# Two-deep buffering for the squared tiles of the input norm and the final norm, with the input norm's squares moved into the recurrence/attention buffer

A Trainium2 kernel in raw Bass, reviewed for correctness before it was run.

## The reference

~~~python
import jax
import jax.numpy as jnp
from jax import lax
import numpy as np
D_MODEL = 1024
BATCH = 1
SEQ = 2048
DEPTH = 2
DEC_BATCH = 8
DEC_SEQ = 4
PAST_LEN = 4096
PAGE_SIZE = 128
N_MIXERS = 2
N_A = (DEPTH + 1) // 2
N_B = DEPTH // 2
D_PLE = 256
EPS = 1e-6
D_RNN = D_MODEL
N_LRU_BLOCKS = 8
LRU_BLOCK = D_RNN // N_LRU_BLOCKS
CONV_W = 4
LRU_C = 8.0
HEAD_DIM = 64
N_HEADS = D_MODEL // HEAD_DIM
N_KV = N_HEADS // 4
GROUP = N_HEADS // N_KV
Q_W = N_HEADS * HEAD_DIM
KV_W = N_KV * HEAD_DIM
D_ATT = Q_W
WINDOW = 128
BLOCK = 128
ALIBI_MAX = 8.0
NEG_INF = -1e30
kernel_name = 'hybrid_rglru_swa_sink_decoder_step'
def _rmsnorm(x, g):
    xf = x.astype(jnp.float32)
    xf = xf * lax.rsqrt(jnp.mean(xf * xf, axis=-1, keepdims=True) + EPS)
    return (xf * g.astype(jnp.float32)).astype(x.dtype)
def _alibi_slopes():
    return jnp.exp2(-ALIBI_MAX * jnp.arange(1, N_HEADS + 1, dtype=jnp.float32) / N_HEADS)
def _causal_conv(x, prev, w, b):
    T = x.shape[1]
    xp = jnp.concatenate([prev.astype(x.dtype), x], axis=1)
    y = b
    for k in range(CONV_W):
        y = y + xp[:, k:k + T] * w[k]
    return y, xp[:, -(CONV_W - 1):]
def _block_diag(x, w, b):
    xb = x.reshape(x.shape[:-1] + (N_LRU_BLOCKS, LRU_BLOCK))
    return jnp.einsum('...nc,ncd->...nd', xb, w).reshape(x.shape) + b
def _rg_lru(xc, h0, wr, br, wi, bi, lam):
    xf = xc.astype(jnp.float32)
    r = jax.nn.sigmoid(_block_diag(xf, wr.astype(jnp.float32), br.astype(jnp.float32)))
    i = jax.nn.sigmoid(_block_diag(xf, wi.astype(jnp.float32), bi.astype(jnp.float32)))
    log_a = -LRU_C * r * jax.nn.softplus(-lam.astype(jnp.float32))
    a = jnp.exp(log_a)
    b = jnp.sqrt(-jnp.expm1(2.0 * log_a)) * (i * xf)
    b = b.at[:, 0].add(a[:, 0] * h0.astype(jnp.float32))
    def combine(left, right):
        return left[0] * right[0], right[0] * left[1] + right[1]
    _, h = lax.associative_scan(combine, (a, b), axis=1)
    return h, h[:, -1]
def _mixer_a(u, h0, conv_prev, w_in, cw, cb, wr, br, wi, bi, lam, w_out):
    xg = u @ w_in
    xb, gate = xg[..., :D_RNN], xg[..., D_RNN:]
    xc, conv_new = _causal_conv(xb, conv_prev, cw, cb)
    h, h_last = _rg_lru(xc, h0, wr, br, wi, bi, lam)
    y = (h.astype(u.dtype) * jax.nn.silu(gate)) @ w_out
    return y, h_last, conv_new
def _sink_attention(q, k, v, dist, valid, sinks, slopes):
    s = jnp.einsum('...qkgd,...skd->...kgqs', q.astype(jnp.float32), k.astype(jnp.float32)) * (HEAD_DIM ** -0.5)
    s = s - slopes[:, :, None, None] * dist.astype(jnp.float32)
    s = jnp.where(valid, s, NEG_INF)
    sink_col = jnp.broadcast_to(sinks.astype(jnp.float32)[:, :, None, None], s.shape[:-1] + (1,))
    p = jax.nn.softmax(jnp.concatenate([s, sink_col], axis=-1), axis=-1)[..., :-1]
    return jnp.einsum('...kgqs,...skd->...qkgd', p, v.astype(jnp.float32))
def _mixer_b(u, kbuf, vbuf, w_in, sinks, w_out):
    Bn, T, _ = u.shape
    proj = u @ w_in
    q = proj[..., :Q_W].reshape(Bn, T, N_KV, GROUP, HEAD_DIM)
    k = proj[..., Q_W:Q_W + KV_W].reshape(Bn, T, N_KV, HEAD_DIM)
    v = proj[..., Q_W + KV_W:Q_W + 2 * KV_W].reshape(Bn, T, N_KV, HEAD_DIM)
    gate = proj[..., Q_W + 2 * KV_W:]
    sink = sinks.reshape(N_KV, GROUP)
    slopes = _alibi_slopes().reshape(N_KV, GROUP)
    if kbuf is None:
        nb = T // BLOCK
        qb = q.reshape(Bn, nb, BLOCK, N_KV, GROUP, HEAD_DIM)
        kb = k.reshape(Bn, nb, BLOCK, N_KV, HEAD_DIM)
        vb = v.reshape(Bn, nb, BLOCK, N_KV, HEAD_DIM)
        def band(xb):
            prev = jnp.concatenate([jnp.zeros_like(xb[:, :1]), xb[:, :-1]], axis=1)
            return jnp.concatenate([prev, xb], axis=2)
        qi = jnp.arange(BLOCK)[:, None]
        si = jnp.arange(2 * BLOCK)[None, :]
        dist = BLOCK + qi - si
        blk = jnp.arange(nb)[:, None, None]
        valid = (dist >= 0) & (dist < WINDOW) & ((blk - 1) * BLOCK + si >= 0)
        o = _sink_attention(qb, band(kb), band(vb), dist, valid[:, None, None], sink, slopes)
        new_k, new_v = k[:, -WINDOW:], v[:, -WINDOW:]
    else:
        W = kbuf.shape[1]
        k_all = jnp.concatenate([kbuf.astype(k.dtype), k], axis=1)
        v_all = jnp.concatenate([vbuf.astype(v.dtype), v], axis=1)
        qi = jnp.arange(T)[:, None]
        si = jnp.arange(W + T)[None, :]
        dist = W + qi - si
        valid = (dist >= 0) & (dist < WINDOW)
        o = _sink_attention(q, k_all, v_all, dist, valid, sink, slopes)
        new_k, new_v = k_all[:, -WINDOW:], v_all[:, -WINDOW:]
    o = o.reshape(Bn, T, Q_W).astype(u.dtype)
    return (o * jax.nn.silu(gate)) @ w_out, new_k, new_v
def _trunk(x, p, lru_h, conv_st, kc, vc, weights):
    (norm_g, final_norm_g, ple_norm_g, w_ple_gate, w_ple_proj, w_in_a, conv_w_a, conv_b_a,
     w_rgate, b_rgate, w_igate, b_igate, lru_lambda, w_out_a, w_in_b, sinks, w_out_b) = weights
    Bn = x.shape[0]
    new_h, new_conv, new_k, new_v = [], [], [], []
    h = x
    for i in range(DEPTH):
        j = i // N_MIXERS
        u = _rmsnorm(h, norm_g[i])
        if i % N_MIXERS == 0:
            h0 = jnp.zeros((Bn, D_RNN), jnp.float32) if lru_h is None else lru_h[j]
            cprev = jnp.zeros((Bn, CONV_W - 1, D_RNN), x.dtype) if conv_st is None else conv_st[j]
            y, hl, cn = _mixer_a(u, h0, cprev, w_in_a[j], conv_w_a[j], conv_b_a[j], w_rgate[j], b_rgate[j],
                                 w_igate[j], b_igate[j], lru_lambda[j], w_out_a[j])
            new_h.append(hl)
            new_conv.append(cn)
        else:
            y, nk, nv = _mixer_b(u, None if kc is None else kc[j], None if vc is None else vc[j],
                                 w_in_b[j], sinks[j], w_out_b[j])
            new_k.append(nk)
            new_v.append(nv)
        h = h + y
        gate = jax.nn.sigmoid((_rmsnorm(h, ple_norm_g[i]) @ w_ple_gate[i]).astype(jnp.float32)).astype(h.dtype)
        h = h + gate * (p[i] @ w_ple_proj[i])
    return (_rmsnorm(h, final_norm_g), jnp.stack(new_h), jnp.stack(new_conv), jnp.stack(new_k), jnp.stack(new_v))
def setup_inputs(seed: int = 0) -> dict:
    key = jax.random.key(seed)
    ks = jax.random.split(key, 26)
    def nrm(k, shape, scale):
        return jax.random.normal(k, shape, jnp.float32) * scale
    a0 = jax.random.uniform(ks[20], (N_A, D_RNN), jnp.float32, 0.9, 0.999)
    s0 = a0 ** (1.0 / LRU_C)
    return {
        'x_prompt': nrm(ks[0], (BATCH, SEQ, D_MODEL), 1.0),
        'x_sample': nrm(ks[1], (DEC_BATCH, DEC_SEQ, D_MODEL), 1.0),
        'p_prompt': nrm(ks[2], (DEPTH, BATCH, SEQ, D_PLE), 1.0),
        'p_sample': nrm(ks[3], (DEPTH, DEC_BATCH, DEC_SEQ, D_PLE), 1.0),
        'state_lru_h': nrm(ks[4], (N_A, DEC_BATCH, D_RNN), 0.5),
        'state_conv': nrm(ks[5], (N_A, DEC_BATCH, CONV_W - 1, D_RNN), 1.0),
        'cache_k': nrm(ks[6], (N_B, DEC_BATCH, WINDOW, N_KV, HEAD_DIM), 1.0),
        'cache_v': nrm(ks[7], (N_B, DEC_BATCH, WINDOW, N_KV, HEAD_DIM), 1.0),
        'norm_g': 1.0 + nrm(ks[8], (DEPTH, D_MODEL), 0.02),
        'final_norm_g': 1.0 + nrm(ks[9], (D_MODEL,), 0.02),
        'ple_norm_g': 1.0 + nrm(ks[10], (DEPTH, D_MODEL), 0.02),
        'w_ple_gate': nrm(ks[11], (DEPTH, D_MODEL, D_MODEL), D_MODEL ** -0.5),
        'w_ple_proj': nrm(ks[12], (DEPTH, D_PLE, D_MODEL), D_PLE ** -0.5),
        'w_in_a': nrm(ks[13], (N_A, D_MODEL, 2 * D_RNN), D_MODEL ** -0.5),
        'conv_w_a': nrm(ks[14], (N_A, CONV_W, D_RNN), CONV_W ** -0.5),
        'conv_b_a': nrm(ks[15], (N_A, D_RNN), 0.01),
        'w_rgate': nrm(ks[16], (N_A, N_LRU_BLOCKS, LRU_BLOCK, LRU_BLOCK), LRU_BLOCK ** -0.5),
        'b_rgate': nrm(ks[17], (N_A, D_RNN), 0.01),
        'w_igate': nrm(ks[18], (N_A, N_LRU_BLOCKS, LRU_BLOCK, LRU_BLOCK), LRU_BLOCK ** -0.5),
        'b_igate': nrm(ks[19], (N_A, D_RNN), 0.01),
        'lru_lambda': jnp.log(s0) - jnp.log1p(-s0),
        'w_out_a': nrm(ks[21], (N_A, D_RNN, D_MODEL), D_RNN ** -0.5),
        'w_in_b': nrm(ks[22], (N_B, D_MODEL, Q_W + 2 * KV_W + D_ATT), D_MODEL ** -0.5),
        'sinks': nrm(ks[23], (N_B, N_HEADS), 0.5),
        'w_out_b': nrm(ks[24], (N_B, D_ATT, D_MODEL), D_ATT ** -0.5),
    }
def reference(x_prompt, x_sample, p_prompt, p_sample, state_lru_h, state_conv, cache_k, cache_v,
              norm_g, final_norm_g, ple_norm_g, w_ple_gate, w_ple_proj, w_in_a, conv_w_a, conv_b_a,
              w_rgate, b_rgate, w_igate, b_igate, lru_lambda, w_out_a, w_in_b, sinks, w_out_b):
    weights = (norm_g, final_norm_g, ple_norm_g, w_ple_gate, w_ple_proj, w_in_a, conv_w_a, conv_b_a,
               w_rgate, b_rgate, w_igate, b_igate, lru_lambda, w_out_a, w_in_b, sinks, w_out_b)
    y_prompt, h_p, conv_p, k_p, v_p = _trunk(x_prompt, p_prompt, None, None, None, None, weights)
    y_sample, h_s, conv_s, k_s, v_s = _trunk(x_sample, p_sample, state_lru_h, state_conv, cache_k, cache_v, weights)
    return (y_prompt, y_sample, h_p, conv_p, k_p, v_p, h_s, conv_s, k_s, v_s)
_drawn_inputs = setup_inputs
def setup_inputs(seed=0):
    import zlib
    import numpy as np
    out = dict(_drawn_inputs(seed))
    spreads = {}
    factors = {'final_norm_g': 8.11, 'ple_norm_g': 29.313, 'b_rgate': 8.0, 'b_igate': 8.0, 'sinks': 7.054}
    for name, (base, spread) in spreads.items():
        noise = np.random.default_rng([zlib.crc32(name.encode()), seed]).standard_normal(out[name].shape)
        drawn = base * np.exp(spread * noise) if base else spread * noise
        out[name] = jnp.asarray(drawn.astype(out[name].dtype))
    for name, factor in factors.items():
        out[name] = (out[name] * factor).astype(out[name].dtype)
    return out
~~~

## The kernel before

This version passed the check below.

Parts that the change does not touch are left out, as marked.

~~~python
from contextlib import ExitStack
import concourse.bass as bass
from concourse import mybir
F32 = mybir.dt.float32
F32R = mybir.dt.float32r
ALU = mybir.AluOpType
ACT = mybir.ActivationFunctionType
AX_X = mybir.AxisListType.X
D = 1024
KT = D // 128
SEQ = 2048
GROUPS = 4
TP = SEQ // GROUPS
NSEQ, ST = 8, 4
SG = NSEQ // GROUPS
TS = SG * ST
T = TP + TS
C = T // 2
TB = C - TS
TAPS = 4
PREV = TAPS - 1
SEG = PREV + ST
PAD = 2
FLAT = TP + PAD + SG * SEG
XBW = FLAT + PREV
S0 = TP + PAD
NH, HD, NKV = 16, 64, 4
WIN = 128
BLK = 128
NB = TP // BLK
NU = NB * NKV
SW = WIN + ST
EPS = 1e-6
MASKED = 1e33
ORDER = [("X", 0), ("X", 1), ("X", 2)]
# ... lines 36 to 54 left out
NBLK = len(ORDER)
AT = {b: c for c, b in enumerate(ORDER)}
RING, STAGE = 4, 2
AHEAD = RING - 1
assert NBLK % RING == 0 and NBLK % STAGE == 0
FILL = (KT - 2) * KT // NU
WHOLE = {max(0, -(-KT * (j - 1) // FILL) - 1): j for j in range(1, KT)}
RI_BEFORE = {2: 0, 3: 1}
RI_BEFORE.update({2 * n: n for n in range(2, KT)})
PAIR = []
# ... lines 65 to 71 left out
def before_in_pair(c):
    return next(p for p in range(c - 1, c - NBLK - 1, -1) if PAIR[p % NBLK] == PAIR[c])
FREE_HEAD = 4
def is_small(c):
    return ORDER[c % NBLK][0] in "Pp"
def slope(head):
    return 2.0 ** (-8.0 * (head + 1) / NH)
V_G0, V_G1, V_P0, V_P1, V_FIN = 0, 8, 16, 24, 32
V_CW, V_CB, V_BR, V_BI, V_LAM, V_SINK, V_SINKS = 40, 72, 80, 88, 96, 104, 120
NVEC = 124
N_IN0, N_FIN, N_PL0, N_IN1, N_PL1 = range(5)
NORMS = 5
DVE_CHAIN, ACT_CHAIN = 130, 8
class Stage:
    def __init__(self, nc, ctx, name, per, head=0, step=1):
        self.sem = ctx.enter_context(nc.semaphore(name))
        self.per, self.head, self.step = per, head, step
    def at(self, g, n):
        if isinstance(g, tuple):
            g, n = g[0], n + g[1] * self.per
        assert (isinstance(g, int) and g) or self.head + n > 0
        return g * (self.per * self.step) + (self.head + n) * self.step
def build(nc, A):
    ctx = ExitStack()
    with ctx:
        base = 16512
        place = [base]
        def sb_at(name, shape, dt, offset):
            return nc.alloc_sbuf_tensor_at(name, [128] + list(shape), dt, offset=offset)
        def sb(name, shape, dt=F32):
            n = 4
# ... lines 103 to 105 left out
            place[0] += (n + 31) // 32 * 32
            return sb_at(name, shape, dt, off)
        H = sb("resid", [KT, T])
        a_at = place[0]
# ... lines 110 to 113 left out
        Q = sb_at("q", [KT, T], F32, a_at)
        LR = sb("lru_or_o", [4, FLAT])
# ... lines 116 to 118 left out
        KS = sb_at("ks", [2, SG, SW], F32, p_at)
        KSX = sb_at("ks_swapped", [2, SG, SW], F32, p_at + 4 * 2 * SG * SW)
        VS = sb_at("vs", [SG, NKV * HD], F32, p_at + 8 * 2 * SG * SW)
        VN = sb_at("vs_new", [SG, NKV * HD], F32, p_at + 8 * 2 * SG * SW + 4 * SG * NKV * HD)
        assert 8 * 2 * SG * SW + 8 * SG * NKV * HD <= 16 * T
        WH = sb("w_hi", [RING, KT, 128], F32R)
        WL = sb("w_lo", [RING, KT, 128], F32R)
        WS = sb("w_stage", [STAGE, KT, 128])
        WRI = sb("w_ri", [2 * KT, 128])
        K = sb("k", [2, BLK + TP])
        KX = sb("k_swapped", [2, BLK + TP])
        V = sb("v", [1 + NB, NKV * HD])
        t_at = place[0]
        XB = sb("conv_in", [2, XBW])
        XC = sb("conv_out", [2, FLAT])
        TR = sb("gate_r", [FLAT])
        AA = sb("decay", [FLAT])
        TH = sb("decay_th", [FLAT])
        TI = sb("gate_i", [FLAT])
        SC = sb_at("scores", [3, 4, 2 * BLK], F32, t_at)
        PT = sb_at("probs_t", [2, 4 * BLK], F32, t_at + 12288)
        VT = sb_at("v_t", [2, T], F32, t_at)
        PS_ = sb_at("p_stage", [2, T], F32, t_at)
        XS = sb_at("x_stage", [2, T], F32, t_at + 8 * T)
        assert 16384 <= place[0] - t_at and 16 * T <= place[0] - t_at
        GH = sb("gate_half", [2, T])
        TG = sb("gate_tanh", [3, T])
        R = sb("inv_rms", [T])
        RN = sb("inv_rms_in0", [T])
        SQ = sb("square", [2, T])
        ACC = sb("square_sum", [T])
        ACCN = sb("square_sum_in0", [T])
        DIST = sb("dist", [2 * BLK])
        DIST0 = sb("dist_first", [2 * BLK])
        TBS = sb("bias_s", [2, SG * SW])
        IDN = sb("identity", [128])
        ONE = sb("ones", [128])
        VEC = sb("vec", [NVEC])
        C1 = sb("lru_c", [2, KT])
        EPT = sb("eps", [1])
        QS = sb("qs", [SG, NKV, 32])
        OS = sb("os", [KT, TS])
        HC = sb("h_carry", [KT])
        HST = sb("h_state", [KT, SG])
        HSO = sb("h_state_out", [KT, SG])
        CC = sb("conv_carry", [KT, PREV])
        CST = sb("conv_state", [KT, SG, PREV])
        CSO = sb("conv_state_out", [KT, SG, PREV])
        MX = sb("row_max", [4, 4])
        NM = sb("row_max_neg", [4, 4])
        ES = sb("sink_exp", [4, 4])
        DEN = sb("row_sum", [4, 4])
        SP = sb("softplus_tmp", [6, KT])
        assert place[0] <= nc.sbuf_usable_end, place[0]
        PSUM = ctx.enter_context(nc.psum_tensor("psum", [128, 8, 512], F32))
        def pair(p):
            return PSUM[:, 2 * p:2 * p + 2, 0:C]
        def halves(ap):
            return ap.rearrange("p (a c) -> p a c", a=2)
        def samples(ap):
            return ap.rearrange("p (s t) -> p s t", t=ST)
        def segments(ap):
            return ap.rearrange("p (s w) -> p s w", w=SEG)
        def stage(name, per, head=0, step=1):
            return Stage(nc, ctx, name, per, head, step)
        consts_in = stage("consts_in", 0, step=16)
        memset_done = stage("memset_done", 0)
        dve_setup = stage("dve_setup", 0)
        act_setup = stage("act_setup", 0)
        w_in = [stage(f"w_in{i}", NBLK // STAGE, step=16) for i in range(STAGE)]
        w_hi = stage("w_hi_done", NBLK)
        w_lo = stage("w_lo_done", NBLK)
        proj_done = stage("proj_done", NBLK, head=1)
        proj_free = stage("proj_free", NBLK, head=FREE_HEAD)
        x_in = [stage(f"x_in{i}", KT // 2, step=16) for i in range(2)]
        h_in = stage("h_in", 1, head=1, step=16)
        state_in = stage("state_in", 2, step=16)
        state_out = stage("state_out", 2, step=16)
        p_in = stage("p_in", 2, step=16)
        ks_in = stage("ks_in", 3, step=16)
        kv_out = stage("kv_out", 3, step=16)
        k_swapped = stage("k_swapped_in", 4, step=16)
        y_out = stage("y_out", 1, step=16)
        end_out = stage("end_out", 0, step=16)
        ops = ("in0", "y0", "pl0", "in1", "y1", "pl1")
        hi = {o: stage(o + "_hi", KT) for o in ops}
        lo = {o: stage(o + "_lo", KT) for o in ops}
        p_hi, p_lo = stage("p_hi_done", 2), stage("p_lo_done", 2)
        norms = ("in0", "fin", "pl0", "in1", "pl1")
        squared = {o: stage("sq_" + o, KT) for o in norms}
        added = {o: stage("add_" + o, KT - 1, head=int(o == "fin")) for o in norms}
        ms_done = stage("ms_done", NORMS)
        root_done = stage("root_done", NORMS)
        h_new = {o: stage("h_" + o, KT) for o in ("in1", "fin")}
        y_fin = stage("y_fin", KT)
        xc_done = stage("xc_done", KT)
        ri_done = stage("ri_done", KT)
        ri_read = stage("ri_read", KT)
        decay_done = stage("decay_done", KT)
        q2_done = stage("q2_done", KT)
        q2_root = stage("q2_root", KT)
        lru_done = stage("lru_done", KT)
        tanh_done = stage("tanh_done", 4 * KT)
        y_val = {o: stage(o + "_val", KT) for o in ("y0", "y1")}
        v_turned = stage("v_turned", 2)
        v_ready = stage("v_ready", 2)
        q_ready = stage("q_ready", 1)
        s_done = stage("s_done", NU + 1)
# ... lines 227 to 241 left out
        def _(sp):
# ... lines 243 to 252 left out
            def group_of(ap, g):
                if isinstance(g, int):
                    return ap[g]
                v = ap[bass.ds(g, 1)]
                if len(ap.shape) == 3:
                    return v.rearrange("a p x -> (a p) x")
                if len(ap.shape) == 4:
                    return v.rearrange("a p x y -> (a p) x y")
                return v.rearrange("a p x y z -> (a p) x y z")
            def load_x(g, k, group):
                if k >= 2 or not isinstance(g, int):
# ... lines 264 to 266 left out
            load_x(0, 1, 0)
            for dst, src in ((VEC[:], A["vec"]), (DIST[:], A["dist"][0]), (DIST0[:], A["dist"][1]),
                             (TBS[:], A["bias_s"]), (IDN[:], A["ident"]), (WRI[:], A["w_ri"])):
                sp.dma_start(dst, src).then_inc(consts_in.sem, 16)
            for j in range(STAGE):
                load_weights(0, j)
# ... lines 273 to 299 left out
                    if c == Q1 + 1:
                        sp.wait_ge(proj_free.sem, proj_free.at(g, AT["k", 1] + 1))
                        for a in (0, 64):
                            b = 64 - a
                            sp.dma_start(KX[a:a + 64, :, BLK:], K[b:b + 64, :, BLK:]).then_inc(k_swapped.sem, 16)
                            sp.dma_start(KSX[a:a + 64, :, :, WIN:], KS[b:b + 64, :, :, WIN:]).then_inc(k_swapped.sem, 16)
                    if c == Q1 + 6:
                        sp.wait_ge(ks_in.sem, ks_in.at(g, 3))
                        sp.wait_ge(v_ready.sem, v_ready.at(g, 2))
                        sp.dma_start(group_of(A["ks_out"], g),
                                     KS[:, :, :, ST:]).then_inc(kv_out.sem, 16)
                        vo = group_of(A["vs_out"], g)
                        sp.dma_start(vo[0:WIN - ST], VS[ST:]).then_inc(kv_out.sem, 16)
                        sp.dma_start(vo[WIN - ST:], VN[0:ST]).then_inc(kv_out.sem, 16)
                    if c == O1 + 4:
                        sp.wait_ge(proj_done.sem, proj_done.at(g, O1 + 1))
                        sp.dma_start(PS_[:], group_of(A["p1"], g)).then_inc(p_in.sem, 16)
                    if c == O1 + 5:
                        load_x((g, 1), 0, g + 1)
                        load_x((g, 1), 1, g + 1)
                    if c > Z1 and (c - Z1) % 2 and (c - Z1) // 2 + 2 < KT:
                        load_x((g, 1), (c - Z1) // 2 + 2, g + 1)
            sp.wait_ge(y_fin.sem, y_fin.at(GROUPS, KT))
            sp.dma_start(A["y_out"][GROUPS], H[:]).then_inc(end_out.sem, 16)
            sp.wait_ge(carry_done.sem, carry_done.at(GROUPS, 0))
            sp.dma_start(A["h_out"], HC[:]).then_inc(end_out.sem, 16)
            sp.dma_start(A["conv_out"], CC[:]).then_inc(end_out.sem, 16)
            sp.dma_start(A["k_out"], K[:, :, 0:BLK]).then_inc(end_out.sem, 16)
            sp.dma_start(A["v_out"], V[:, 0, :]).then_inc(end_out.sem, 16)
            sp.wait_ge(end_out.sem, 5 * 16)
            sp.wait_ge(y_out.sem, y_out.at(GROUPS, 0))
            sp.wait_ge(state_out.sem, state_out.at(GROUPS, 0))
            sp.wait_ge(kv_out.sem, kv_out.at(GROUPS, 0))
            for j in range(AHEAD):
                sp.wait_ge(w_in[j % STAGE].sem, w_in[j % STAGE].at(GROUPS, j // STAGE + 1))
        @block.gpsimd
        def _(pool):
            def split_low(g, j):
                n = 2 if is_small(j) else KT
                pool.wait_ge(w_hi.sem, w_hi.at(g, j + 1))
                nc.gpsimd.tensor_tensor(WL[:, j % RING, 0:n, :], WS[:, j % STAGE, 0:n, :],
                                        WH[:, j % RING, 0:n, :].bitcast(F32), ALU.subtract).then_inc(w_lo.sem, 1)
            def add_square(g, o, k):
                acc = ACCN if o == "in0" else ACC
                slot = {"fin": 0, "in0": 1}.get(o, k % 2)
                pool.wait_ge(squared[o].sem, squared[o].at(g, k + 1))
                if k >= 2:
                    pool.wait_ge(added[o].sem, added[o].at(g, k - 1))
                nc.gpsimd.tensor_tensor(acc[:], acc[:], SQ[:, slot, :], ALU.add).then_inc(added[o].sem, 1)
            def y_value(g, o, i, t):
                pool.wait_ge(silu_done.sem, silu_done.at(g, i + 1))
                tg = TG[:, t % 3]
                if o == "y0":
                    nc.gpsimd.tensor_tensor(tg[:, 0:TP], tg[:, 0:TP], LR[:, t % 4, 0:TP], ALU.mult)
                    ins = nc.gpsimd.tensor_tensor(samples(tg[:, TP:T]), samples(tg[:, TP:T]),
                                                  segments(LR[:, t % 4, S0:])[:, :, PREV:], ALU.mult)
                else:
                    pool.wait_ge(o_read.sem, o_read.at(g, 4 * (t // 2) + NB))
                    nc.gpsimd.tensor_tensor(tg[:, 0:TP], tg[:, 0:TP], LR[:, t % 4, 0:TP], ALU.mult)
                    ins = nc.gpsimd.tensor_tensor(tg[:, TP:T], tg[:, TP:T], OS[:, t, :], ALU.mult)
                ins.then_inc(y_val[o].sem, 1)
            def y_low(g, o, t, dst_lo, dst_hi):
                pool.wait_ge(hi[o].sem, hi[o].at(g, t + 1))
                nc.gpsimd.tensor_tensor(dst_lo[:, t, :], TG[:, t % 3, :], dst_hi[:, t, :].bitcast(F32),
                                        ALU.subtract).then_inc(lo[o].sem, 1)
            nc.gpsimd.memset(ONE[:], 1.0).then_inc(memset_done.sem, 1)
            for t in (HC, CC, K, KX, V, QS):
                nc.gpsimd.memset(t[:], 0.0).then_inc(memset_done.sem, 1)
            nc.gpsimd.memset(ACC[:], 0.0).then_inc(added["fin"].sem, 1)
            nc.gpsimd.memset(EPT[:], EPS).then_inc(memset_done.sem, 1)
            for j in range(STAGE):
                split_low(0, j)
            for k in range(1, KT):
                add_square(0, "in0", k)
            for j in range(STAGE, AHEAD):
                split_low(0, j)
            with pool.Fori(0, GROUPS) as g:
                for c in range(NBLK):
                    kind, m = ORDER[c - 1] if c else ("", 0)
                    if kind == "G":
                        y_value(g, "y0", m, m)
                        split_low(g, c + AHEAD)
                        y_low(g, "y0", m, Blo, Bhi)
                        continue
                    if kind == "g":
                        split_low(g, c + AHEAD)
                        if m in (1, 3, 4, 6):
                            kv = (1, 3, 4, 6).index(m)
                            for t in (2 * kv, 2 * kv + 1):
                                y_value(g, "y1", KT + t, t)
                            for t in (2 * kv, 2 * kv + 1):
                                y_low(g, "y1", t, Alo, Ahi)
                        continue
                    sum_first = m and kind in "Oo" or kind in "Pp"
                    if not kind or not sum_first:
                        split_low(g, c + AHEAD)
                    if m and kind in "Oo":
                        add_square(g, "pl0" if kind == "O" else "pl1", m)
                    if kind == "P" and m > 1:
                        add_square(g, "in1", m - 1)
                    if kind == "P" and m == KT - 1:
                        add_square(g, "in1", m)
                    if kind == "p":
                        if m > 1:
                            add_square(g, "fin", m - 1)
                        if m < KT - 1:
                            add_square((g, 1), "in0", m + 1)
                    if kind and sum_first:
                        split_low(g, c + AHEAD)
                add_square(g, "fin", KT - 2)
                add_square(g, "fin", KT - 1)
        @block.scalar
        def _(act):
            chain = [0]
            def link(g, ins):
                chain[0] += 1
                ins.then_inc(act_chain.sem, 1)
                act.wait_ge(act_chain.sem, act_chain.at(g, chain[0]))
            def split_high(g, j):
                act.wait_ge(w_in[j % STAGE].sem, w_in[j % STAGE].at(g, j // STAGE + 1))
                if not (isinstance(g, int) and j < RING):
                    act.wait_ge(proj_done.sem, proj_done.at(g, j - RING + 1))
                n = 2 if is_small(j) else KT
                nc.scalar.activation(WH[:, j % RING, 0:n, :], WS[:, j % STAGE, 0:n, :], ACT.Copy).then_inc(w_hi.sem, 1)
            def square(g, o, k, src):
                acc = ACCN if o == "in0" else ACC
                slot = {"fin": 0, "in0": 1}.get(o, k % 2)
                back = 1 if o in ("fin", "in0") else 2
                if k > back:
                    act.wait_ge(added[o].sem, added[o].at(g, k - back))
                nc.scalar.activation(acc[:] if k == 0 else SQ[:, slot, :], src, ACT.Square).then_inc(squared[o].sem, 1)
            def scaled_high(g, o, k, dst, src, col):
                nc.scalar.activation(dst, src, ACT.Copy, scale=VEC[:, col:col + 1]).then_inc(hi[o].sem, 1)
            def x_tile(g, k):
                act.wait_ge(x_in[k % 2].sem, x_in[k % 2].at(g, k // 2 + 1))
                square(g, "in0", k, XS[:, k % 2, :])
                scaled_high(g, "in0", k, Ahi[:, k, :], XS[:, k % 2, :], V_G0 + k)
            def root(g, n, banks, dst):
                act.wait_ge(ms_done.sem, ms_done.at(g, n + 1))
                nc.scalar.activation(halves(dst), PSUM[:, banks:banks + 2, 0:C], ACT.Sqrt, scale=1.0 / D,
                                     bias=EPT[:, 0:1]).then_inc(root_done.sem, 1)
            def gate_tanh(g, c, o=None):
                t = ORDER[c][1]
                act.wait_ge(proj_free.sem, proj_free.at(g, c + 1))
                if o and t >= 3:
                    act.wait_ge(lo[o].sem, lo[o].at(g, t - 2))
                nc.scalar.activation(TG[:, t % 3 if o else t % 2, :], GH[:, t % 2, :], ACT.Tanh).then_inc(tanh_done.sem, 1)
            def gates(g, n):
                act.wait_ge(ri_done.sem, ri_done.at(g, n + 1))
                if n:
                    act.wait_ge(lru_done.sem, lru_done.at(g, n))
                hw = FLAT // 2
                two = lambda ap: ap.rearrange("p (a c) -> p a c", a=2)
                nc.scalar.activation(two(TI[:]), PSUM[:, 6:8, 0:hw], ACT.Tanh, scale=0.5,
                                     bias=VEC[:, V_BI + n:V_BI + n + 1])
                nc.scalar.activation(two(TR[:]), PSUM[:, 4:6, 0:hw], ACT.Tanh, scale=0.5,
                                     bias=VEC[:, V_BR + n:V_BR + n + 1]).then_inc(ri_read.sem, 1)
                act.wait_ge(ri_read.sem, ri_read.at(g, n + 1))
                nc.scalar.activation(TH[:], TR[:], ACT.Tanh, scale=C1[:, 1, n:n + 1], bias=C1[:, 1, n:n + 1])
                link(g, nc.scalar.activation(AA[:], TR[:], ACT.Exp, scale=C1[:, 0, n:n + 1], bias=C1[:, 0, n:n + 1]))
                nc.scalar.activation(TR[:], AA[:], ACT.Square).then_inc(decay_done.sem, 1)
            def decay_root(g, n):
                act.wait_ge(q2_done.sem, q2_done.at(g, n + 1))
                nc.scalar.activation(TR[:], TR[:], ACT.Sqrt, scale=0.25).then_inc(q2_root.sem, 1)
            def y_high(g, o, t, dst):
                act.wait_ge(y_val[o].sem, y_val[o].at(g, t + 1))
                nc.scalar.activation(dst[:, t, :], TG[:, t % 3, :], ACT.Copy).then_inc(hi[o].sem, 1)
            def exps(g, ev, sc, width):
                s = ev if ev == 0 else 1 + (ev - 1) % 3
                act.wait_ge(nm_ready.sem, nm_ready.at(g, ev + 1))
                for i in range(4):
                    nc.scalar.activation(sc[:, i, 0:width], sc[:, i, 0:width], ACT.Exp, bias=NM[:, s, i:i + 1],
                                         accum_out=DEN[:, s, i:i + 1])
                nc.scalar.activation(ES[:, s, :], ES[:, s, :], ACT.Exp).then_inc(exp_done.sem, 1)
            act.wait_ge(consts_in.sem, 6 * 16)
            act.wait_ge(dve_setup.sem, 2)
            nc.scalar.activation(SP[:, 1, :], SP[:, 0, :], ACT.Exp, scale=-1.0).then_inc(act_setup.sem, 1)
            act.wait_ge(dve_setup.sem, 3)
            act.wait_ge(memset_done.sem, 8)
            for j in range(STAGE):
                split_high(0, j)
            for k in range(KT):
                x_tile(0, k)
            for j in range(STAGE, AHEAD):
                split_high(0, j)
            with act.Fori(0, GROUPS) as g:
                chain[0] = 0
                for c in range(NBLK):
# ... lines 488 to 502 left out
                    if kind in "Oo":
                        o, V_P, dst = ("pl0", V_P0, Ahi) if kind == "O" else ("pl1", V_P1, Bhi)
                        act.wait_ge(proj_free.sem, proj_free.at(g, c + 1))
                        square(g, o, m, H[:, m, :])
                        scaled_high(g, o, m, dst[:, m, :], H[:, m, :], V_P + m)
                        if m == 6:
                            l = int(kind == "o")
                            act.wait_ge(p_in.sem, p_in.at(g, l + 1))
                            if l:
                                act.wait_ge(kv_out.sem, kv_out.at(g, 3))
                            nc.scalar.activation(Phi[:], PS_[:], ACT.Copy).then_inc(p_hi.sem, 1)
                    if c in (Z0, L1, Z1):
# ... lines 515 to 522 left out
                    if kind == "P":
                        act.wait_ge(h_new["in1"].sem, h_new["in1"].at(g, m + 1))
                        square(g, "in1", m, H[:, m, :])
                        scaled_high(g, "in1", m, Bhi[:, m, :], H[:, m, :], V_G1 + m)
                    if kind == "p":
                        act.wait_ge(h_new["fin"].sem, h_new["fin"].at(g, m + 1))
                        square(g, "fin", m, H[:, m, :])
                    if c in (Q1 + 1, Q1 + 2):
                        t = c - Q1 - 1
                        act.wait_ge(v_turned.sem, v_turned.at(g, t + 1))
                        nc.scalar.activation(V[:, 1:, t * 128:(t + 1) * 128],
                                             PSUM[:, 6 + t, :].rearrange("p (b f) -> p b f", f=128), ACT.Copy)
# ... lines 535 to 537 left out
                    if c == G1 - 1:
# ... lines 539 to 542 left out
                        exps(g, 1, SC[:, 0], 2 * BLK)
                        act.wait_ge(t_done.sem, t_done.at(g, 1))
                        nc.scalar.activation(PT[:, 0, :], PSUM[:, 6, :], ACT.Copy)
                        nc.scalar.activation(PT[0:ST, 1, :], PSUM[0:ST, 7, :], ACT.Copy).then_inc(pt_ready.sem, 1)
                        for u in range(NU):
                            kv, b = divmod(u, NB)
                            if u + 1 < NU:
                                exps(g, u + 2, SC[:, (u + 1) % 3], 2 * BLK)
                            act.wait_ge(t_done.sem, t_done.at(g, u + 2))
                            nc.scalar.activation(PT[:], PSUM[:, 6:8, :], ACT.Copy).then_inc(pt_ready.sem, 1)
                            if u in WHOLE:
                                split_high(g, G1 + WHOLE[u] + AHEAD)
                            act.wait_ge(o_done.sem, o_done.at(g, u + 2))
                            s = 2 * (kv % 2)
                            nc.scalar.activation(LR[:, s:s + 2, b * BLK:(b + 1) * BLK],
                                                 PSUM[:, 6, 0:2 * BLK].rearrange("p (j q) -> p j q", j=2),
                                                 ACT.Copy).then_inc(o_read.sem, 1)
# ... lines 560 to 566 left out
                assert chain[0] == ACT_CHAIN, chain[0]
            act.wait_ge(ms_done.sem, ms_done.at(GROUPS, 1))
            nc.scalar.activation(halves(R[:]), PSUM[:, 6:8, 0:C], ACT.Sqrt, scale=1.0 / D,
                                 bias=EPT[:, 0:1]).then_inc(root_done.sem, 1)
        @block.vector
        def _(dve):
# ... lines 573 to 578 left out
            def product(g, c):
                dve.wait_ge(proj_done.sem, proj_done.at(g, c + 1))
            def low(g, o, k, dst_lo, dst_hi, src, col):
                dve.wait_ge(hi[o].sem, hi[o].at(g, k + 1))
                v.scalar_tensor_tensor(dst_lo[:, k, :], src, VEC[:, col:col + 1], dst_hi[:, k, :].bitcast(F32),
                                       ALU.mult, ALU.subtract).then_inc(lo[o].sem, 1)
            def inverse(g, n, dst):
                dve.wait_ge(root_done.sem, root_done.at(g, n + 1))
                link(g, v.reciprocal(dst, dst))
            def conv(g, n, p):
# ... lines 589 to 602 left out
                link(g, v.tensor_scalar(xc, xb[:, 0:FLAT], VEC[:, V_CW + n:V_CW + n + 1],
                                        VEC[:, V_CB + n:V_CB + n + 1], ALU.mult, ALU.add))
                for k in range(1, TAPS):
                    w = V_CW + KT * k + n
                    ins = v.scalar_tensor_tensor(xc, xb[:, k:k + FLAT], VEC[:, w:w + 1], xc, ALU.mult, ALU.add)
                    if k < PREV:
                        link(g, ins)
# ... lines 610 to 613 left out
            def recur(g, n):
                dve.wait_ge(decay_done.sem, decay_done.at(g, n + 1))
                v.scalar_tensor_tensor(TR[:], TR[:], 1.0, TH[:], ALU.add, ALU.mult).then_inc(q2_done.sem, 1)
                dve.wait_ge(xc_done.sem, xc_done.at(g, n + 1))
                v.scalar_tensor_tensor(TI[:], TI[:], 1.0, XC[:, n % 2, :], ALU.add, ALU.mult)
                link(g, v.memset(segments(AA[:, S0:])[:, :, PREV - 1], 0.0))
                dve.wait_ge(q2_root.sem, q2_root.at(g, n + 1))
                link(g, v.tensor_tensor(TI[:], TI[:], TR[:], ALU.mult))
                link(g, v.tensor_copy(segments(TI[:, S0:])[:, :, PREV - 1], HST[:, n]))
                if n >= 4:
                    dve.wait_ge(y_val["y0"].sem, y_val["y0"].at(g, n - 3))
                link(g, v.tensor_tensor_scan(LR[:, n % 4, :], AA[:], TI[:], HC[:, n:n + 1], ALU.mult, ALU.add))
                v.tensor_copy(HSO[:, n], segments(LR[:, n % 4, S0:])[:, :, SEG - 1])
                v.tensor_copy(HC[:, n:n + 1], LR[:, n % 4, TP - 1:TP]).then_inc(lru_done.sem, 1)
            def half_gate(g, c, slot, r):
                product(g, c)
                v.scalar_tensor_tensor(halves(GH[:, slot, :]), pair(PAIR[c]), 0.5, halves(r), ALU.mult,
                                       ALU.mult).then_inc(proj_free.sem, 1)
            def silu(g, i):
                dve.wait_ge(tanh_done.sem, tanh_done.at(g, (i if i < KT else i + KT) + 1))
                tg = TG[:, i % KT % 3, :]
                v.scalar_tensor_tensor(tg, tg, 1.0, GH[:, i % 2, :], ALU.add, ALU.mult)\
                 .then_inc(silu_done.sem, 1)
            def embed(g, c, i, m, o):
                s = m % 2
                dve.wait_ge(tanh_done.sem, tanh_done.at(g, i + 1))
                product(g, c + 1)
                v.scalar_tensor_tensor(halves(GH[:, s, :]), halves(TG[:, s, :]), 1.0, pair(3), ALU.add,
                                       ALU.mult).then_inc(proj_free.sem, 1)
                dve.wait_ge(proj_free.sem, proj_free.at(g, c + 2))
                v.scalar_tensor_tensor(H[:, m, :], GH[:, s, :], 0.5, H[:, m, :], ALU.mult, ALU.add)\
                 .then_inc(h_new[o].sem, 1)
            def final(g, k):
# ... lines 647 to 654 left out
            def scores(g, u):
# ... lines 656 to 658 left out
                for i in range(4):
                    ins = v.scalar_tensor_tensor(sc[:, i, :], DIST[:] if b else DIST0[:],
                                                 -slope(4 * kv + 2 * (i % 2) + i // 2),
                                                 PSUM[:, 4 + i // 2, (i % 2) * 2 * BLK:(i % 2 + 1) * 2 * BLK],
                                                 ALU.mult, ALU.add)
                ins.then_inc(s_read.sem, 1)
                dve.wait_ge(s_read.sem, s_read.at(g, u + 2))
                row_max(g, u + 1, sc, V_SINK + 4 * kv)
            def divide(g, ev, sc, width):
                s = ev if ev == 0 else 1 + (ev - 1) % 3
                dve.wait_ge(exp_done.sem, exp_done.at(g, ev + 1))
                link(g, v.tensor_tensor(DEN[:, s, :], DEN[:, s, :], ES[:, s, :], ALU.add))
                link(g, v.reciprocal(DEN[:, s, :], DEN[:, s, :]))
                for i in range(4):
# ... lines 673 to 687 left out
            y = SP[:, 1, :]
            setup(v.tensor_scalar(SP[:, 2, :], y, 2.0, None, ALU.add))
            setup(v.reciprocal(SP[:, 2, :], SP[:, 2, :]))
            setup(v.tensor_tensor(SP[:, 2, :], SP[:, 2, :], y, ALU.mult))
# ... lines 692 to 694 left out
            for d in (15, 13, 11, 9, 7, 5, 3):
                setup(v.scalar_tensor_tensor(q, q, 1.0 / d, z2, ALU.add, ALU.mult))
            setup(v.scalar_tensor_tensor(q, q, 1.0, z, ALU.add, ALU.mult))
            setup(v.tensor_scalar(SP[:, 5, :], SP[:, 5, :], 0.0, None, ALU.max))
            setup(v.scalar_tensor_tensor(q, q, 2.0, SP[:, 5, :], ALU.mult, ALU.add))
            setup(v.tensor_scalar(C1[:, 0, :], q, -4.0, None, ALU.mult))
            setup(v.tensor_scalar(C1[:, 1, :], q, 4.0, None, ALU.mult))
# ... lines 702 to 705 left out
            with dve.Fori(0, GROUPS) as g:
# ... lines 707 to 709 left out
                for c in range(NBLK):
# ... lines 711 to 726 left out
                    if kind in "Oo":
# ... lines 728 to 730 left out
                        product(g, c)
                        v.tensor_tensor(halves(H[:, m, :]), pair(PAIR[c]), halves(H[:, m, :]), ALU.add)\
                         .then_inc(proj_free.sem, 1)
                        if m:
# ... lines 735 to 740 left out
                    if kind in "Zz":
# ... lines 742 to 747 left out
                        if kind == "z":
                            for k in ((0, 1) if m == 0 else (m + 1,)):
                                if k < KT:
                                    low((g, 1), "in0", k, Alo, Ahi, XS[:, k % 2, :], V_G0 + k)
                        embed(g, c, i, m, "in1" if kind == "Z" else "fin")
                        if m == KT - 1 and kind == "Z":
                            low(g, "in1", m, Blo, Bhi, H[:, m, :], V_G1 + m)
# ... lines 755 to 779 left out
                    if c == G1 - 1:
# ... lines 781 to 783 left out
                        v.tensor_tensor(ss.rearrange("p (a w) -> p a w", a=2), PSUM[:, 4:6, 0:SG * SW], TBS[:],
                                        ALU.add).then_inc(s_read.sem, 1)
                        dve.wait_ge(s_read.sem, s_read.at(g, 1))
                        row_max(g, 0, s4, V_SINKS)
# ... lines 788 to 817 left out
        def _(pe):
            def project(g, c, hi_t, lo_t, ready, k0=0, k1=None):
# ... lines 820 to 832 left out
                if k1 == nk:
                    ins.then_inc(proj_done.sem, 1)
            def mean_square(g, o, acc, roots):
                pe.wait_ge(added[o].sem, added[o].at(g, KT - 1))
                if roots:
                    pe.wait_ge(root_done.sem, root_done.at(g, roots))
                for a in range(2):
                    ins = nc.tensor.matmul(PSUM[:, 4 + a, 0:C], ONE[:], acc[:, a * C:(a + 1) * C], start=True, stop=True)
                ins.then_inc(ms_done.sem, 1)
            def final_sum(g):
                pe.wait_ge(added["fin"].sem, added["fin"].at(g, 0))
                pe.wait_ge(proj_free.sem, proj_free.at(g, 0))
                for a in range(2):
# ... lines 846 to 871 left out
            def key_half(kv, par):
                return kv % 2 == par
            def unit_scores(g, u):
                kv, b = divmod(u, NB)
# ... lines 876 to 1012 left out
def kernel(**inputs):
# ... lines 1014 to 1017 left out
    def by_group(prompt, sample, extra=0):
# ... lines 1019 to 1021 left out
        out[:GROUPS, TP:] = sample.reshape(GROUPS, TS, f)
        return np.ascontiguousarray(out.reshape(-1, T, f // 128, 128).transpose(0, 3, 2, 1))
    def w_block(w, m):
        return w[:, m * 128:(m + 1) * 128].reshape(-1, 128, 128).transpose(1, 0, 2)
    win_a, win_b = i["w_in_a"][0], i["w_in_b"][0]
    take = {"X": (win_a, 0), "G": (win_a, KT), "O": (i["w_out_a"][0], 0), "Z": (i["w_ple_gate"][0], 0),
# ... lines 1028 to 1032 left out
    def cols(v):
        return v.reshape(KT, 128).T
    heads = np.array([4 * kv + 2 * j + par for kv in range(NKV) for par in range(2) for j in range(2)])
    sinks = i["sinks"][0]
# ... lines 1037 to 1080 left out
    aps = {k: nc.dram_tensor(k, v.shape, F32, kind="ExternalInput").ap() for k, v in arrays.items()}
    aps.update({k: nc.dram_tensor(k, v, F32, kind="ExternalOutput").ap() for k, v in outs.items()})
    build(nc, aps)
    r = run_bass_kernel_spmd(nc, [arrays], core_ids=[0]).results[0]
    y = r["y_out"][1:].transpose(0, 3, 2, 1).reshape(GROUPS, T, D)
    return (
        y[:, :TP].reshape(1, SEQ, D),
        y[:, TP:].reshape(NSEQ, ST, D),
# ... lines 1089 to 1098 left out
~~~

## The change

Squares for the "fin" and "in0" norms used to share `SQ`, one slot each, so ScalarE had to wait for every GpSimd addition before writing the next square. The new helper `square_of` puts the "in0" squares in rows 0 and 1 of `LR`, which is idle while the next group's input is being prepared. "fin" then gets both slots of `SQ`. All norms now follow one rule: square k waits only for the addition of square k-2, so ScalarE can run one tile further ahead of GpSimd.

~~~diff
--- before.py
+++ after.py
@@ -178,8 +178,10 @@
         def samples(ap):
             return ap.rearrange("p (s t) -> p s t", t=ST)
         def segments(ap):
             return ap.rearrange("p (s w) -> p s w", w=SEG)
+        def square_of(o, k):
+            return LR[:, k % 2, 0:T] if o == "in0" else SQ[:, k % 2, :]
         def stage(name, per, head=0, step=1):
             return Stage(nc, ctx, name, per, head, step)
         consts_in = stage("consts_in", 0, step=16)
         memset_done = stage("memset_done", 0)
@@ -340,13 +342,12 @@
                 nc.gpsimd.tensor_tensor(WL[:, j % RING, 0:n, :], WS[:, j % STAGE, 0:n, :],
                                         WH[:, j % RING, 0:n, :].bitcast(F32), ALU.subtract).then_inc(w_lo.sem, 1)
             def add_square(g, o, k):
                 acc = ACCN if o == "in0" else ACC
-                slot = {"fin": 0, "in0": 1}.get(o, k % 2)
                 pool.wait_ge(squared[o].sem, squared[o].at(g, k + 1))
                 if k >= 2:
                     pool.wait_ge(added[o].sem, added[o].at(g, k - 1))
-                nc.gpsimd.tensor_tensor(acc[:], acc[:], SQ[:, slot, :], ALU.add).then_inc(added[o].sem, 1)
+                nc.gpsimd.tensor_tensor(acc[:], acc[:], square_of(o, k), ALU.add).then_inc(added[o].sem, 1)
             def y_value(g, o, i, t):
                 pool.wait_ge(silu_done.sem, silu_done.at(g, i + 1))
                 tg = TG[:, t % 3]
                 if o == "y0":
@@ -422,13 +423,11 @@
                 n = 2 if is_small(j) else KT
                 nc.scalar.activation(WH[:, j % RING, 0:n, :], WS[:, j % STAGE, 0:n, :], ACT.Copy).then_inc(w_hi.sem, 1)
             def square(g, o, k, src):
                 acc = ACCN if o == "in0" else ACC
-                slot = {"fin": 0, "in0": 1}.get(o, k % 2)
-                back = 1 if o in ("fin", "in0") else 2
-                if k > back:
-                    act.wait_ge(added[o].sem, added[o].at(g, k - back))
-                nc.scalar.activation(acc[:] if k == 0 else SQ[:, slot, :], src, ACT.Square).then_inc(squared[o].sem, 1)
+                if k > 2:
+                    act.wait_ge(added[o].sem, added[o].at(g, k - 2))
+                nc.scalar.activation(acc[:] if k == 0 else square_of(o, k), src, ACT.Square).then_inc(squared[o].sem, 1)
             def scaled_high(g, o, k, dst, src, col):
                 nc.scalar.activation(dst, src, ACT.Copy, scale=VEC[:, col:col + 1]).then_inc(hi[o].sem, 1)
             def x_tile(g, k):
                 act.wait_ge(x_in[k % 2].sem, x_in[k % 2].at(g, k // 2 + 1))
~~~

## The check

The check is the build for the chip, then a run in the instruction-level simulator with its race detector on. The run must end, and the outputs must be finite and agree with the reference within bounds. The ways it can end:

A. it passes
B. a data race: two accesses to the same memory (SBUF, PSUM or DRAM) that nothing orders, a PSUM bank conflict among them
C. a semaphore race: a wait that different increments can meet, or an increment or clear that is not ordered with a wait and can change what the wait sees
D. deadlock or hang: instructions wait on each other for ever, whether the build finds the cycle, the simulator stops, or the run times out
E. NaN or inf turns up in an output or on the way
F. wrong values: finite, but they differ from the reference by more than the check allows
G. a read of memory that was never written or still holds another tile's data, or an access out of bounds
H. the build refuses the kernel: no space, an operand or instruction that the hardware rules do not allow, or a check of the builder such as low-precision accumulation
I. the chip stops the program with an error

## The review, before the run

**Shapes.** `FLAT` is 512 + 2 + 2·7 = 528 and `T` is 520. `LR[:, k % 2, 0:T]` therefore stays inside its row and matches `acc[:]`. `LR` takes its own space from `sb`, before `p_at`. The visible aliases are of `a_at` (`Q`), `p_at` and `t_at`, and none covers `LR`.

**Wait counts.** GpSimd adds squares k = 1..7, so the n-th increment of `added[o]` means square n has been consumed. Square k reuses the slot of square k-2 and waits `added[o].at(g, k - 2)` when k > 2. Square 1 takes slot 1, square 2 takes slot 0, and square 3 waits for add 1. Square 0 goes to the accumulator. The head of 1 on `added["fin"]` and the tuple form `(g, 1)` shift this correctly. Writer and reader both use `square_of`, so the slots agree.

**Deadlock.** Every new wait is weaker than the one it replaces. GpSimd's own waits are unchanged, including `added[o].at(g, k - 1)` for the accumulator. No cycle can appear.

**Entry to `LR`: least trusted place.** "in0" squares 1 and 2 of the next group wait for no addition, so older users of rows 0 and 1 must already be finished.
- The last readers are GpSimd's y1 products, t = 4 in row 0 and t = 5 in row 1. They increment `y_val["y1"]`, and ScalarE waits for each in `y_high`.
- ScalarE reaches an "o" block only past `proj_free.at(g, c + 1)`. That needs an O1 product, which contracts over all eight `Ahi` tiles and so needs all of `y_high`.
- `x_tile((g, 1), k)` also overwrites `Ahi[:, k, :]`, which the O1 products read. Its call is in lines not shown, but it must come after those products, as it did in the version that passed.
- ScalarE's own attention writes to `LR` come before `o_read`, which GpSimd awaits before those y1 products.
- VectorE's reads of rows 0 and 1 in `recur` end by n = 5. `gates` awaits `lru_done` for n = 6 and 7.

**Exit from `LR`.** The next writer is `tensor_tensor_scan(LR[:, n % 4, :]` in `recur` of the next group.
- GpSimd's seventh "in0" add gates `mean_square` through `added[o].at(g, KT - 1)`. From there `ms_done` leads to ScalarE's `root`, and `root_done` to VectorE's `inverse` for `RN`.
- The convolution mixes tokens, so its input has to be scaled by `RN` first, and `recur` follows `xc_done`. The scan cannot overtake the adds.
- The scan writes all 528 columns. The y1 path rewrites columns 0:512 and takes samples from `OS`. No leftover square is read.

**First group.** The prologue writes squares into an untouched `LR`. Each add waits on `squared`, so nothing unwritten is read.

**`SQ` for "fin".**
- Slot 1 was last read by the pl1 add of square 7, slot 0 by that of square 6. ScalarE awaits `h_new["fin"]`, which depends on `R` from the pl1 root, and so on all seven pl1 additions.
- After "fin", the next user is pl0 of the following group. Its source `H` is reloaded only after `final`, which depends on the fin root and thus on `final_sum` after every fin add. Both slots are free by then.

**Side effects of looser waits.** `ACC` and `ACCN` are still written by ScalarE only at k = 0. Reuse of `XS` needs its readers, the square, `scaled_high` and `low`, to be finished. The adds do not read `XS`, so the weaker add wait exposes nothing there. Tile `lo` still waits on `hi`, which follows the square on ScalarE.

**Numerics.** Values and order of addition are unchanged.

What remains is a use of `LR` or of an `SQ` slot inside omitted lines. The visible roles make that unlikely.

A 92%, B 5%, C 0.5%, D 0.5%, E 0.5%, F 0.7%, G 0.3%, H 0.4%, I 0.1%.

Forecast: A

## The result

The version passed the check.

## Which parts matter

Each of these was run through the same check:

- the change without its part at lines 426 to 430 (from `slot = {"fin": 0, "in0": 1}.get(o, k % 2)`) of the kernel before: read memory that it had not written, or went out of bounds ("RuntimeError: Attempt to read data for sbuf tensor lru_or_o_55 (id: 12) accessed memory that's uninitialized")

## Why

**Writer and reader must move together.** GpSimd now adds `square_of(o, k)`, and ScalarE writes `acc[:] if k == 0 else square_of(o, k)`. One run decides this point. With the ScalarE part left out, the simulator refused the read: "Attempt to read data for sbuf tensor lru_or_o_55 (id: 12) accessed memory that's uninitialized".

`LR` is not in the memset list `(HC, CC, K, KX, V, QS)`. The prologue's `add_square(0, "in0", k)` reads it before any scan or attention output has reached it. In the full version each add first waits on `squared[o].at(g, k + 1)`, and that increment belongs to the activation that filled the same row.

**Slot reuse inside a norm.** There are two slots, and square k waits for the addition of square k-2. Square 3 returns to slot 1 after add 1, square 4 to slot 0 after add 2. `added[o]` gains seven increments per group, for k = 1..7, and `at((g, 1), k - 2)` adds one group of seven. A wait on `k - 3` would let ScalarE overwrite a square still being read (not run).

**Why "in0" had to leave `SQ`.** In the "p" blocks GpSimd issues `add_square(g, "fin", m - 1)` and `add_square((g, 1), "in0", m + 1)` in alternation, so both norms are live at once. Giving both `SQ[:, k % 2, :]` would set two streams on the same two slots with no common counter (not run).

**Entry to `LR`.** The last readers of rows 0 and 1 are the y1 products for t = 4 and 5.
- They increment `y_val["y1"]`, which `y_high` awaits on ScalarE itself before writing `Ahi`.
- Each O1 product contracts over all eight tiles of that operand.
- `x_tile((g, 1), 0)` overwrites `Ahi[:, 0, :]`, while its square goes to `ACCN`. The first `LR` write comes one tile later, in ScalarE's program order.
- The `Ahi` hazard already existed in the version that passed, so its ordering now covers `LR` as well.

**Exit from `LR`.** The next writer is `tensor_tensor_scan(LR[:, n % 4, :]`. For n below 4, `recur` has no wait on GpSimd's products. The protection is the norm chain: `pe.wait_ge(added[o].sem, added[o].at(g, KT - 1))`, then `ms_done`, `root` and `inverse` for `RN`, then the scaled convolution and `xc_done`. The calls that close this chain are partly in omitted lines. The pass under the race detector supports it, and no run isolates it.

**`SQ` for "fin".** Entry is guarded by the pl1 root, which ScalarE runs only after `ms_done`, hence after all pl1 additions. On the way out, GpSimd issues `add_square(g, "fin", KT - 1)` as the last instruction of its trip, ahead of the next trip's `y_value(g, "y0", m, m)`. ScalarE awaits that value before any pl0 square.

**Deadlock and values.** Every changed wait has a lower threshold than before or is gone (k = 2 for "fin" and "in0"), so no cycle is added. The additions keep their order and the values they add.

The evidence does not settle whether the looser waits save time, nor how much slack the `LR` exit has.

## On a chip

The simulator pass gives no timing: the Trainium skill's page "SBUF — State Buffer" says a VectorE instruction with two SBUF inputs contends with a GpSimd instruction that reads SBUF, so whether the extra run-ahead shortens the kernel on a chip is open. Nothing shown is a chip run.

## The review in hindsight

The forecast was right. The deciding step was the entry argument: the last readers of rows 0 and 1 signal `y_val["y1"]`, O1 contracts over all `Ahi` tiles, and `x_tile` overwrites `Ahi`, a hazard the earlier version had already passed with. The exit argument through the "in0" mean and `RN` completed it.

The line "Writer and reader both use `square_of`, so the slots agree", together with "nothing unwritten is read", is exactly what the run with the ScalarE part left out bears on: without that agreement the read of `LR` is uninitialised.

More than one step rested on lines not shown. The release of `SQ` after "fin" was argued through the reload of `H` and `final`, which lie partly in omitted lines. GpSimd's code order gives a second chain, whose `y_high` calls are also not shown: the last "fin" adds precede the next group's y0 values, which ScalarE awaits in `y_high` before pl0.

## What to carry to other kernels

When a scratch operand moves to another buffer, change writer and reader through one shared index function; the run with only the reader moved failed on an uninitialised read. Check the first use before the loop, where the borrowed buffer holds nothing yet. For a borrowed buffer, find the last readers and writers before entry and the first writer after exit, and name the semaphore chain for each; an older hazard on another buffer can point to such a chain, but check that the chain passes through the borrowed buffer's own last accesses.
